# A change to a kernel

A Trainium2 kernel in Tile. Each change is traced through the code before it is run; then its result is given, and at the end why.

## The inputs

From the reference program:

~~~python
D_MODEL = 1024
BATCH = 1
SEQ = 256
DEPTH = 2
CHUNK = 64
Q_BLOCK = 128
N_A_LAYERS = (DEPTH + 1) // 2
N_B_LAYERS = DEPTH - N_A_LAYERS
A_HEADS = 16
A_HEAD_DIM = D_MODEL // A_HEADS
B_HEADS = 16
NOPE_DIM = 64
ROPE_DIM = 32
V_DIM = 64
Q_RANK = 768
KV_RANK = 256
ROPE_THETA = 10000.0
N_EXPERTS = 16
N_GROUPS = 4
EXPERTS_PER_GROUP = N_EXPERTS // N_GROUPS
GROUP_SCORE_TOP = 2
TOP_K = 2
D_EXPERT = 512
EPS = 1e-6
DEPTH_2 = 4
N_MIXERS = 3
N_RET = (DEPTH_2 + 2) // 3
N_MOBA = (DEPTH_2 + 1) // 3
N_DIFF = DEPTH_2 // 3
RET_HEADS = 4
RET_DK = D_MODEL // RET_HEADS
RET_DV = 2 * RET_DK
RET_CHUNK = 128
ROPE_BASE = 10000.0
ATTN_HEADS = 16
HEAD_DIM = D_MODEL // ATTN_HEADS
MOBA_BLOCK = 256
MOBA_TOPK = 3
MOBA_Q_CHUNK = 16
DIFF_HEADS = ATTN_HEADS // 2
DIFF_V_DIM = 2 * HEAD_DIM
ATTN_Q_BLOCK = 128
REL_BUCKETS = 32
REL_MAX_EXACT = REL_BUCKETS // 2
REL_MAX_DISTANCE = 1024
D_FF = 4 * D_MODEL
NEG = -1e30
_drawn_inputs = setup_inputs
def setup_inputs(seed=0):
    out = dict(first_inputs(seed))
    for name, value in second_inputs(seed + 1).items():
        if name != "x":
            out[name + "_2"] = value
    return out
def setup_inputs(seed=0):
    import zlib
    import numpy as np
    out = dict(_drawn_inputs(seed))
    spreads = {}
    factors = {'b_norm_g': 8.0,
     'b_q_norm_g': 8.0,
     'moba_q_norm_2': 8.0,
     'moba_k_norm_2': 8.0,
     'diff_q_norm_2': 8.0,
     'diff_k_norm_2': 8.0,
     'diff_subln_2': 22.395}
    for name, (base, spread) in spreads.items():
        noise = np.random.default_rng([zlib.crc32(name.encode()), seed]).standard_normal(out[name].shape)
        drawn = base * np.exp(spread * noise) if base else spread * noise
        out[name] = __import__('jax').numpy.asarray(drawn.astype(out[name].dtype))
    for name, factor in factors.items():
        out[name] = (out[name] * factor).astype(out[name].dtype)
    return out
~~~

## The kernel

This version passes the check below. Parts that the changes do not touch are left out, as marked.

~~~python
import math
from contextlib import ExitStack, contextmanager
import numpy as np
import concourse.bass as bass
import concourse.tile as tile
from concourse import mybir
from concourse._compat import with_exitstack
F32 = mybir.dt.float32
F32R = mybir.dt.float32r
BF = mybir.dt.bfloat16
I32 = mybir.dt.int32
AF = mybir.ActivationFunctionType
OP = mybir.AluOpType
AX = mybir.AxisListType
PSUM = bass.MemoryType.PSUM
D = 1024
S = 256
NT = S // 128
EPS = 1e-6
NEG = -1e30
UNIT = 2048
RAW = 5
PEM = ()
SPL=range(0,1000,3)
HL = 6
EARLY = 2
MF = {13: 2, 14: 2, 15: 4}
PLAN0=[0,0,3,5,0,0,1,0,0,0,7,1,1,0,0,0,1,1,4,2]
PLAN1 = [0, 0, 0, 0, 5, 0, 0, 5, 0, 0, 5, 5]
ORDER = "aggsduusd"
def shape_constants():
    f = np.float32
    p = np.arange(128)
    ident = np.eye(128, dtype=f)
    inv = f(10000.0) ** (-np.arange(0, 256, 2, dtype=f) / f(256))
    ang = (np.arange(S, dtype=f)[:, None] * inv[None, :].astype(f)).astype(f)
    cos, sin = np.cos(ang).T.astype(f), np.sin(ang).T.astype(f)
    dec = np.zeros((128, 4, S), np.float64)
    rel = np.arange(S)[None, :] - p[:, None]
    for h in range(4):
        lg = math.log(1.0 - 2.0 ** (-5.0 - h))
        dec[:, h] = np.where(rel >= 0, np.exp(np.maximum(rel, 0) * lg), 0.0) / 16.0
    tri = (p[:, None] <= p[None, :]).astype(f)
    stri = (p[:, None] < p[None, :]).astype(f)
    causal = np.where(p[:, None] >= p[None, :], 0.0, NEG).astype(f)
    chunk = np.where(p[:, None] // 64 >= p[None, :] // 64, 0.0, NEG).astype(f)
    ret = np.concatenate([cos, sin, dec.reshape(128, -1).astype(f)], axis=1)
    slot = np.broadcast_to(np.arange(64, dtype=f), (128, 64))
    fold = np.concatenate([np.eye(64, dtype=f)] * 2, axis=0)
    first = np.concatenate([tri, stri, causal, chunk, slot, fold, (p % 64)[:, None].astype(f)], axis=1)
    j = np.arange(384)
    dist = np.maximum(255 - j, 0)
    nf = np.maximum(dist, 1).astype(f)
    large = 16 + (np.log(nf / f(16)) / f(math.log(64.0)) * f(16)).astype(np.int32)
    bucket = np.where(dist < 16, dist, np.minimum(large, 31))
    oh = (bucket[None, :] == np.arange(32)[:, None]).astype(f)
    fut = np.zeros((32, 384), f)
    fut[:16, 256:] = NEG
    inv16 = f(10000.0) ** (-np.arange(16, dtype=f) / f(16))
    rope = np.zeros((32, 16), f)
    rope[:] = inv16
    narrow = np.concatenate([oh, fut, rope], axis=1)
    sel = np.zeros((16, 16, 128), f)
    for h in range(16):
        sel[h, h] = 1.0
    return {"ident": ident, "ret": ret, "first": first, "narrow": narrow,
            "sel": sel.reshape(16, 2048)}
class Net:
    def __init__(self, ctx, tc, I, C, out):
# ... lines 70 to 72 left out
        self.ph = "pre"
        self.nu = 0
        self.queue, self.plan = [], []
        self.finish = lambda: None
        self.one = e(tc.tile_pool(name="one", bufs=1))
        self.raw = e(tc.tile_pool(name="raw", bufs=RAW))
        self.hp = e(tc.tile_pool(name="hp", bufs=1))
        self.cm = e(tc.tile_pool(name="cm", bufs=2))
        self.sm = e(tc.tile_pool(name="sm", bufs=3))
        self.c = self.one.tile([128, 8], F32, name="c")
        nc.sync.dma_start(self.c, I["c"].rearrange("b (k p) -> p (b k)", p=128))
        self.ident = self.one.tile([128, 128], F32, name="ident")
        nc.sync.dma_start(self.ident, C["ident"])
        self.C = C
        self.x = self.one.tile([128, NT, D], F32, name="x")
    def bank(self, tag):
        return self.ps.tile([128, 512], F32, name="%s__%s_" % (tag, self.ph), tag=tag, bufs=self.banks[tag])
    def pacc(self):
        return self.bank("acc")
    def ppj(self):
        return self.bank("pj")
    def pat(self):
        return self.bank("at")
    def psc(self):
        return self.bank("sc")
    def load(self, ap, k, n):
        raw = self.raw.tile([128, UNIT], F32, name="raw", tag="raw")
        rv = raw[:, :k * n].rearrange("p (k n) -> p k n", k=k)
        self.nc.sync.dma_start(rv, ap)
        return rv
    def unit(self, ap, k, n):
        nc = self.nc
        r = self.load(ap, k, n).rearrange("p k n -> p (k n)")
        wh, wl = [], []
        step = max(1, self.part // n)
        for k0 in range(0, k, step):
            m = min(step, k - k0)
            h = self.hl.tile([128, self.part], F32R, name="wh", tag="wh")
            l = self.hl.tile([128, self.part], F32R, name="wl", tag="wl")
            p = r[:, k0 * n:(k0 + m) * n]
            nc.scalar.copy(h[:, :m * n], p)
            self.nu += 1
            eng = nc.gpsimd if self.nu in SPL else nc.vector
            eng.tensor_tensor(l[:, :m * n], p, h[:, :m * n].bitcast(F32), OP.subtract)
            wh += [h[:, i * n:i * n + n] for i in range(m)]
            wl += [l[:, i * n:i * n + n] for i in range(m)]
        return wh, wl
    def rows(self, w, k0, kn, c0, cn):
        return w[k0 * 128:(k0 + kn) * 128, c0:c0 + cn].rearrange("(k p) n -> p k n", p=128)
    def tok_mm(self, ps, hT, tok, unit, kn, k0, first, last):
        mm = self.nc.tensor.matmul
        hi, lo = hT
        wh, wl = unit
        t = slice(tok * 128, tok * 128 + 128)
        for k in range(kn):
            mm(ps, hi[:, k0 + k, t], wh[k], start=first and k == 0, stop=False)
            mm(ps, hi[:, k0 + k, t], wl[k], start=False, stop=False)
            mm(ps, lo[:, k0 + k, t], wh[k], start=False, stop=last and k == kn - 1)
    def feat_mm(self, ps, hT, unit, kn, c0, cn=128):
        mm = self.nc.tensor.matmul
        hi, lo = hT
        wh, wl = unit
        c = slice(c0, c0 + cn)
        for k in range(kn):
            mm(ps, wh[k][:, c], hi[:, k, :], start=k == 0, stop=False)
            mm(ps, wh[k][:, c], lo[:, k, :], start=False, stop=False)
            mm(ps, wl[k][:, c], hi[:, k, :], start=False, stop=k == kn - 1)
    def acc_mm(self, acc, aT, units, first, last):
        mm = self.nc.tensor.matmul
        hi, lo = aT
        n = len(units)
# ... lines 144 to 155 left out
    def to_T(self, src, dst, k0, tok, n=4, ident=None):
        nc = self.nc
        hi, lo = dst
        ps = self.pat()
        pv = ps.rearrange("p (k t) -> p k t", k=4)
        for k in range(n):
            nc.tensor.transpose(pv[:, k, :], src[:, k * 128:(k + 1) * 128], self.ident)
        d = hi[:, k0:k0 + n, tok * 128:tok * 128 + 128]
        nc.scalar.copy(d, pv[:, :n, :])
        nc.vector.tensor_tensor(lo[:, k0:k0 + n, tok * 128:tok * 128 + 128], pv[:, :n, :], d.bitcast(F32), OP.subtract)
    def new_hT(self, k=8, tag="hT"):
        hi = self.hp.tile([128, k, S], F32R, name="hTh", tag=tag + "h")
        lo = self.hp.tile([128, k, S], F32R, name="hTl", tag=tag + "l")
        return hi, lo
    def new_aT(self, k=4, bufs=2):
        hi = self.wk.tile([128, k, S], F32R, name="aTh", tag="aTh", bufs=bufs)
        lo = self.wk.tile([128, k, S], F32R, name="aTl", tag="aTl", bufs=bufs)
        return hi, lo
    @contextmanager
    def phase(self, name, **banks):
        self.ph = name.replace("_", "")
        self.banks = banks or dict(acc=4, pj=2, at=2)
        with self.tc.tile_pool(name=name, bufs=2, reuse_waits="tile") as p, \
                self.tc.tile_pool(name=name + "_ps", bufs=1, space=PSUM, reuse_waits="tile") as ps:
            self.wk, self.ps = p, ps
            yield
    def bcast_row(self, ap_row, n=D, tag="gb"):
        g = (self.gbs if tag == "gb" else self.wk).tile([128, n], F32, name="gb", tag=tag)
        self.nc.scalar.dma_start(g, bass.AP(tensor=ap_row.tensor, offset=ap_row.offset, ap=[[0, 128], [1, n]]))
        return g
    def rsqrt(self, v, n):
        nc = self.nc
        y = self.sm.tile([128, n], F32, name="rsy", tag="rsy%d" % n)
        a = self.sm.tile([128, n], F32, name="rsa", tag="rsa%d" % n)
        h = self.sm.tile([128, n], F32, name="rsh", tag="rsh%d" % n)
# ... lines 191 to 202 left out
    def rstd(self, srcs, n, scales=None):
# ... lines 204 to 206 left out
        ss = self.sm.tile([128, c, m], F32, name="ss", tag="ss%d_%d" % (c, m))
        for i, pieces in enumerate(srcs):
            for j, p in enumerate(pieces):
                junk = self.jk.tile([128, 512], F32, name="junk", tag="junk")
                w = p.shape[-1]
                nc.scalar.activation(junk[:, :w], p, AF.Square, accum_out=ss[:, i, j:j + 1])
        v = self.sm.tile([128, c], F32, name="var", tag="var%d" % c)
# ... lines 214 to 219 left out
    def prenorm(self, g_row):
        nc, x = self.nc, self.x
        gb = self.bcast_row(g_row)
        hT = self.new_hT()
        for tok in range(NT):
            for half in range(2):
                c = slice(half * 512, half * 512 + 512)
                xg = self.cm.tile([128, 512], F32, name="xg", tag="xg")
                nc.vector.tensor_tensor(xg, x[:, tok, c], gb[:, c], OP.mult)
                self.to_T(xg, hT, half * 4, tok)
        r = self.rstd([[x[:, tok, 0:512], x[:, tok, 512:1024]] for tok in range(NT)], D)
        return hT, r
    def add_x(self, acc, scale=None):
        nc, x = self.nc, self.x
        for tok in range(NT):
            for half in range(2):
                xs = x[:, tok, half * 512:half * 512 + 512]
                if scale is None:
                    nc.vector.tensor_tensor(xs, acc[tok][half], xs, OP.add)
                else:
                    nc.vector.scalar_tensor_tensor(xs, acc[tok][half], scale[:, tok:tok + 1], xs,
                                                   op0=OP.mult, op1=OP.add)
# ... lines 242 to 254 left out
    def heads(self, proj, mix, wo, gate=None):
        nc, x = self.nc, self.x
        aT = (self.wk.tile([128, 8, S], F32R, name="aTh", tag="aTh", bufs=1),
              self.wk.tile([128, 8, S], F32R, name="aTl", tag="aTl", bufs=1))
        def add(xs, ps, g):
            if gate is not None:
                t = self.cm.tile([128, 512], F32, name="xg", tag="xg").rearrange("p (t n) -> p t n", t=xs.shape[1])
                nc.vector.tensor_tensor(t, ps, g, OP.mult)
                ps = t
            nc.vector.tensor_tensor(xs, ps, xs, OP.add)
# ... lines 265 to 289 left out
    def new_acc(self):
        return [[self.pacc() for _ in range(2)] for _ in range(NT)]
    def mlp(self, i):
        with self.phase("mlp%d" % i):
            self._mlp(i)
    def _mlp(self, i):
        nc = self.nc
        hT, r = self.prenorm(self.I["norm2_2"][i])
        r2 = self.sm.tile([128, NT], F32, name="r2", tag="r2")
        nc.vector.tensor_tensor(r2, r, r, OP.mult)
        wu, wd = self.I["w_up_2"][i], self.I["w_down_2"][i]
        acc = self.new_acc()
        def up(c):
            aT = self.new_aT()
            for j in range(2):
# ... lines 305 to 308 left out
                rl = self.wk.tile([128, 512], F32, name="rl", tag="rl")
# ... lines 310 to 316 left out
        def down(c, aT):
            us = [self.unit(self.rows(wd, c * 4 + 2 * j, 2, 0, 1024), 2, 1024) for j in range(2)]
            self.acc_mm(acc, aT, us, c == 0, c == 7)
        def up_tok():
            aT = self.new_aT()
            us = [self.unit(self.rows(wu, 0, 8, j * 256, 256), 8, 256) for j in range(2)]
            for tok in range(NT):
                ps = self.ppj()
                for j in range(2):
                    self.tok_mm(ps[:, j * 256:j * 256 + 256], hT, tok, us[j], 8, 0, True, True)
                rl = self.wk.tile([128, 512], F32, name="rl", tag="rl")
                nc.scalar.activation(rl, ps, AF.Relu)
                nc.vector.tensor_tensor(rl, rl, rl, OP.mult)
                self.to_T(rl, aT, 0, tok)
            return aT
# ... lines 332 to 337 left out
    def retention(self, i, j):
        with self.phase("ret%d" % i):
            self._retention(i, j)
    def _retention(self, i, j):
        nc = self.nc
        const = self.wk.tile([128, 1536], F32, name="rconst", tag="rconst", bufs=1)
# ... lines 344 to 348 left out
        acc = self.new_acc()
        def rotary(c0):
# ... lines 351 to 355 left out
            a = self.wk.tile([128, 2, S], F32, name="rota", tag="rota")
            b = self.wk.tile([128, 2, S], F32, name="rotb", tag="rotb")
            o = self.wk.tile([128, 2, S], F32, name="rot", tag="rot", bufs=4)
# ... lines 359 to 363 left out
        def proj(h):
            v = self.wk.tile([128, NT, 512], F32, name="rv", tag="rv")
            g = self.wk.tile([128, NT, 512], F32, name="rg", tag="rg")
# ... lines 367 to 379 left out
        def mix(h, q, k, v, g):
# ... lines 381 to 385 left out
            sd = self.wk.tile([128, 384], F32, name="sd", tag="sd")
# ... lines 387 to 391 left out
            for tok in range(NT):
# ... lines 393 to 397 left out
                ss = self.sm.tile([128, 1], F32, name="oss", tag="oss")
                junk = self.jk.tile([128, 512], F32, name="junk", tag="junk")
# ... lines 400 to 403 left out
                og = self.wk.tile([128, 512], F32, name="og", tag="og")
# ... lines 405 to 407 left out
        def out(h, aT):
            us = [self.unit(self.rows(wo, h * 4 + 2 * m, 2, 0, 1024), 2, 1024) for m in range(2)]
            self.acc_mm(acc, aT, us, h == 0, h == 3)
# ... lines 411 to 414 left out
    def probs(self, q, k, bias, qb, scale=1.0):
# ... lines 416 to 424 left out
        rs = self.sm.tile([128, 2, 2], F32, name="rs", tag="rs")
        for s in range(2):
            p = self.wk.tile([128, 2, nk], F32, name="p", tag="p%d" % qb)
            mx = self.sm.tile([128, 2], F32, name="m", tag="m")
# ... lines 429 to 437 left out
    def flip(self, blocks):
        nc = self.nc
        pt = self.pat()
        n = len(blocks)
        for b, p in enumerate(blocks):
            nc.tensor.transpose(pt[:, b * 128:b * 128 + 128], p, self.ident)
        t = self.wk.tile([128, 512], F32, name="pT", tag="pT", bufs=2)
        nc.scalar.copy(t[:, :n * 128], pt[:, :n * 128])
        return [t[:, b * 128:b * 128 + 128] for b in range(n)]
    def attend(self, q, k, v, bias, qb, scale=1.0):
        nc = self.nc
        nb = qb + 1
        o = self.wk.tile([128, 256], F32, name="o", tag="o")
# ... lines 451 to 463 left out
    def make_bias(self):
        nc = self.nc
        n = self.mods.tile([32, 768], F32, name="narrow", tag="gate", bufs=1)
        nc.scalar.dma_start(n, self.C["narrow"][:, 0:768])
        self.dist = nc.dram_tensor("bias_by_distance", (16, 384), F32, kind="Internal").ap()
        self.bias = nc.dram_tensor("bias_rows", (16, 128, 385), F32, kind="Internal").ap()
        rb = self.b1.tile([32, 16], F32, name="rb", tag="rb")
        nc.scalar.dma_start(rb, self.I["rel_bias_2"])
        ps = self.pat()
        nc.tensor.matmul(ps[:16, :384], rb, n[:, 0:384], start=True, stop=True)
        r = self.b1.tile([16, 384], F32, name="bd", tag="bd")
        nc.vector.tensor_tensor(r, ps[:16, :384], n[:16, 384:768], OP.add)
        nc.scalar.dma_start(self.dist, r)
    def spread_bias(self):
        d = self.dist
        for g in range(4):
            self.nc.scalar.dma_start(self.bias[4 * g:4 * g + 4, :, 0:384],
                                     bass.AP(tensor=d.tensor, offset=d.offset + g * 4 * 384,
                                             ap=[[384, 4], [0, 128], [1, 384]]))
    def load_bias(self, g):
        t = self.wk.tile([128, 4, 256], F32, name="bias", tag="bias", bufs=3)
        self.nc.scalar.dma_start(t, bass.AP(tensor=self.bias.tensor, offset=self.bias.offset + g * 4 * 128 * 385 + 127,
                                            ap=[[384, 128], [128 * 385, 4], [1, 256]]))
        return t
    def head_gain(self, ap, factor):
        nc = self.nc
        g = self.sm.tile([128, 1], F32, name="hg", tag="hg")
        for s in range(2):
            nc.scalar.dma_start(g[s * 64:s * 64 + 64], ap.rearrange("(p o) -> p o", o=1))
        if factor != 1.0:
            nc.vector.tensor_scalar(g, g, factor, None, op0=OP.mult)
        return g
    def attn_layer(self, i, kind):
        with self.phase(kind, sc=4, pj=2, at=2):
            self._attn_layer(i, kind)
    def _attn_layer(self, i, kind):
        nc, I = self.nc, self.I
        diff = kind == "diff"
# ... lines 502 to 504 left out
        if diff:
# ... lines 506 to 508 left out
            pr = self.wk.tile([128, 2, 64], F32, name="lpr", tag="lam")
            nc.vector.tensor_tensor(pr, lv[:, :, 0, :], lv[:, :, 1, :], OP.mult)
            l2 = self.sm.tile([128, 2], F32, name="l2", tag="l2")
            nc.vector.tensor_reduce(l2, pr, AX.X, OP.add)
            nc.scalar.activation(l2, l2, AF.Exp)
            nlam = self.sm.tile([128, 1], F32, name="nlam", tag="nlam")
# ... lines 515 to 519 left out
        def proj(g):
# ... lines 521 to 524 left out
            ss = self.sm.tile([128, NT, 8], F32, name="qss", tag="qss")
            pss = []
            for tok in range(NT):
# ... lines 528 to 530 left out
                sq = self.wk.tile([128, 512], F32, name="sq", tag="sq")
                nc.scalar.activation(sq, ps, AF.Square, scale=r[:, tok:tok + 1])
                nc.vector.tensor_reduce(ss[:, tok, :], sq.rearrange("p (h d) -> p h d", d=64), AX.X, OP.add)
                qk = self.wk.tile([128, 512], F32, name="qk", tag="qk", bufs=4)
# ... lines 535 to 538 left out
            qT = self.wk.tile([128, 2, S], F32, name="qT", tag="qT", bufs=3)
            kT = self.wk.tile([128, 2, S], F32, name="kT", tag="kT", bufs=3)
# ... lines 541 to 551 left out
            v = self.wk.tile([128, NT, 256], F32, name="v", tag="v", bufs=3)
# ... lines 553 to 557 left out
        def mix(g, aT, qT, kT, v, bias):
            def q(h):
                return qT[h % 2 * 64:h % 2 * 64 + 64, h // 2, :]
            def k(h):
                return kT[h % 2 * 64:h % 2 * 64 + 64, h // 2, :]
            def bq(h, qb):
                return bias[:, h, 128 - qb * 128:256]
            for qb in range(NT):
                nb = qb + 1
                if diff:
                    o = self.wk.tile([128, 256], F32, name="o", tag="o")
# ... lines 569 to 580 left out
                    ss = self.sm.tile([128, 2], F32, name="dss", tag="dss")
                    for dh in range(2):
                        junk = self.jk.tile([128, 512], F32, name="junk", tag="junk")
# ... lines 584 to 595 left out
    def prepare(self):
        nc, I = self.nc, self.I
        nc.scalar.activation(self.c, self.c, AF.Silu)
        rows = self.b1.tile([128, 2, 128], F32, name="vrows", tag="vrows")
# ... lines 600 to 611 left out
        self.cols = self.b1.tile([128, 2, 128], F32, name="vcols", tag="vcols")
        ps = self.pat()
# ... lines 614 to 617 left out
        f = self.b1.tile([128, 641], F32, name="first", tag="first")
# ... lines 619 to 621 left out
        self.identb = self.b1.tile([16, 16], BF, name="identb", tag="identb")
        nc.vector.tensor_copy(self.identb, self.ident[0:16, 0:16])
        self.ones = self.b1.tile([128, 128], F32, name="ones", tag="ones")
        nc.vector.memset(self.ones, 1.0)
    def rope(self):
        nc, I = self.nc, self.I
        pi = self.b1.tile([128, NT], I32, name="pi", tag="pi")
        nc.scalar.dma_start(pi, I["positions"].rearrange("b (t p) -> p (b t)", p=128))
        pf = self.b1.tile([128, NT], F32, name="pf", tag="pf")
        nc.vector.tensor_copy(pf, pi)
        inv = self.b1.tile([128, 16], F32, name="inv", tag="inv")
        nc.scalar.dma_start(inv, bass.AP(tensor=self.C["narrow"].tensor, offset=self.C["narrow"].offset + 768,
                                         ap=[[0, 128], [1, 16]]))
        ang = self.b1.tile([128, NT, 16], F32, name="ang", tag="ang")
        n = self.b1.tile([128, NT, 16], F32, name="angn", tag="angn")
# ... lines 637 to 639 left out
        nc.vector.tensor_scalar(n, ang, 1.0 / (2 * math.pi), big, op0=OP.mult, op1=OP.add)
        nc.vector.tensor_scalar(n, n, big, None, op0=OP.subtract)
        c1 = 6.28125
        c2 = float((np.array([2 * math.pi - c1], np.float32).view(np.uint32) & np.uint32(0xfffff000)).view(np.float32)[0])
# ... lines 644 to 646 left out
        s = self.b1.tile([128, NT, 16], F32, name="hs", tag="hs")
# ... lines 648 to 651 left out
        self.rc = self.b1.tile([128, NT, 2, 16], F32, name="rc", tag="rc")
        self.rsn = self.b1.tile([128, NT, 2, 16], F32, name="rsn", tag="rsn")
# ... lines 654 to 656 left out
        nc.vector.tensor_scalar(self.rc, self.rc, 1.0, None, op0=OP.add)
    def column(self, name, k0):
        j, at = self.col[name]
        return self.cols[:, j, at + k0 // 128:at + k0 // 128 + 8]
    def mod(self, w, c0, bias, gain=None):
        nc = self.nc
        self.nmod += 1
        col = self.b1.tile([128, 8], F32, name="mod", tag="mod%d" % self.nmod)
        eng = nc.gpsimd if self.nmod in PEM else nc.vector
        spot = {}
        def step(u):
            half = u // 2
            r = self.load(self.rows(w, u % 2 * 4, 4, c0 + half * 512, 512), 4, 512)
            if u % 2 == 0:
                spot["acc"] = self.mods.tile([128, 512], F32, name="macc", tag="macc")
            acc = spot["acc"]
            for k in range(4):
                kk = u % 2 * 4 + k
                if kk == 0:
                    i = eng.tensor_scalar(acc, r[:, k, :], self.c[:, 0:1], None, op0=OP.mult)
                else:
                    i = eng.scalar_tensor_tensor(acc, r[:, k, :], self.c[:, kk:kk + 1], acc, op0=OP.mult,
                                                       op1=OP.add)
            with self.tc.issue_after(i.ins):
                self.finish()
            if u % 2:
                self.finish = lambda: total(acc, slice(4 * half, 4 * half + 4))
        def total(acc, c):
            self.finish = lambda: None
            ps = self.pat()
            for f in range(4):
                nc.tensor.matmul(ps[:, f:f + 1], acc[:, f * 128:f * 128 + 128], self.ones[:, 0:1], start=True, stop=True)
            self.mark = nc.vector.tensor_tensor(col[:, c], ps[:, 0:4], bias[:, c], OP.add).ins
            if gain is not None:
                nc.vector.scalar_tensor_tensor(col[:, c], col[:, c], 1.0, gain[:, c], op0=OP.add, op1=OP.mult)
        self.queue += [lambda u=u: step(u) for u in range(4)]
        return col
    def gate(self, col):
        nc = self.nc
        self.finish()
        ps = self.pat()
        nc.tensor.transpose(ps[0:8, 0:128], col, self.ident)
        row = self.b1.tile([8, 128], F32, name="mrow", tag="mrow")
        nc.vector.tensor_copy(row, ps[0:8, 0:128])
        g = self.mods.tile([128, D], F32, name="gate", tag="gate", bufs=1)
        for half in range(2):
            ps = self.pat()
            for k in range(4):
                kk = half * 4 + k
                nc.tensor.matmul(ps[:, k * 128:k * 128 + 128], self.ident[0:8, kk:kk + 1].to_broadcast([8, 128]), row,
                                 start=True, stop=True)
            nc.scalar.copy(g[:, half * 512:half * 512 + 512], ps)
        return g
    def spare(self):
        self.fill(self.plan.pop(0) if self.plan else 0)
    def fill(self, n=None):
        for _ in range(len(self.queue) if n is None else min(n, len(self.queue))):
            self.queue.pop(0)()
        if not self.queue:
            self.finish()
    def split_mod(self, hi, lo, ps, A, SH, k, both=False):
        nc = self.nc
        t = self.mods.tile([128, S], F32, name="hm", tag="hm", bufs=3)
        if len(hi.shape) == 3:
            t = t.rearrange("p (a b) -> p a b", a=hi.shape[1])
        nc.scalar.activation(hi, ps, AF.Identity, bias=SH[:, k:k + 1], scale=A[:, k:k + 1])
        if both:
            nc.scalar.activation(t, ps, AF.Identity, bias=SH[:, k:k + 1], scale=A[:, k:k + 1])
        else:
            nc.vector.tensor_scalar(t, ps, A[:, k:k + 1], SH[:, k:k + 1], op0=OP.mult, op1=OP.add)
        nc.vector.tensor_tensor(lo, t, hi.bitcast(F32), OP.subtract)
    def modnorm(self, A, SH, diag=None):
        nc, x = self.nc, self.x
        self.finish()
        if diag is None:
            r = self.rstd([[x[:, tok, 0:512], x[:, tok, 512:1024]] for tok in range(NT)], D)
            diag = self.b1.tile([128, NT, 128], F32, name="diag", tag="diag")
# ... lines 734 to 745 left out
    def add_gated(self, acc, G):
        nc, x = self.nc, self.x
        for tok in range(NT):
            for half in range(2):
                c = slice(half * 512, half * 512 + 512)
                t = self.cm.tile([128, 512], F32, name="xg", tag="xg")
                nc.vector.tensor_tensor(t, acc[tok][half], G[:, c], OP.mult)
                nc.vector.tensor_tensor(x[:, tok, c], x[:, tok, c], t, OP.add)
    def forgetting(self, A, SH, G):
        with self.phase("fgt", sc=4, pj=2, at=2):
            self._forgetting(A, SH, G)
    def _forgetting(self, A, SH, G):
# ... lines 758 to 760 left out
        wf = self.wk.tile([128, 8, 16], F32, name="wf", tag="wf", bufs=1)
        nc.scalar.dma_start(wf, self.rows(w, 0, 8, 3072, 16))
        bf = self.bcast_row(I["a_b_f"][0], 16, tag="bf")
        lf = self.wk.tile([128, NT, 16], F32, name="lf", tag="lf", bufs=1)
        ps = self.pat()
# ... lines 766 to 770 left out
        z = self.wk.tile([128, NT, 16], F32, name="z", tag="z", bufs=1)
# ... lines 772 to 777 left out
        ncum = self.wk.tile([16, S], F32, name="ncum", tag="ncum", bufs=1)
        ps = self.pat()
# ... lines 780 to 783 left out
        def proj(g):
            b0 = self.wk.tile([128, 4, 128], F32, name="b0", tag="b0")
            b1 = self.wk.tile([128, 4, S], F32, name="b1", tag="b1")
# ... lines 787 to 798 left out
            qT = self.wk.tile([128, 2, S], F32, name="qT", tag="qT")
            kT = self.wk.tile([128, 2, S], F32, name="kT", tag="kT")
# ... lines 801 to 808 left out
            v = self.wk.tile([128, NT, 256], F32, name="v", tag="v")
# ... lines 810 to 815 left out
        def mix(g, aT, qT, kT, v, b0, b1):
            for qb in range(NT):
                o = self.attend(lambda h: qT[h % 2 * 64:h % 2 * 64 + 64, h // 2, :],
                                lambda h: kT[h % 2 * 64:h % 2 * 64 + 64, h // 2, :],
                                lambda kb, h: v[:, kb, h * 64:h * 64 + 64],
                                lambda h, qb: (b1 if qb else b0)[:, h, :], qb)
                self.to_T(o, aT, 2 * g, qb, n=2)
        self.heads(proj, mix, wo, G)
    def turn(self, dst, src, cos, sin, shape):
        nc = self.nc
        a = self.wk.tile([128, 4, 2, 16], F32, name="ta", tag="ta")
        b = self.wk.tile([128, 4, 2, 16], F32, name="tb", tag="tb")
        n = shape[1]
        a, b = a[:, :n], b[:, :n]
        nc.vector.tensor_tensor(a, src, cos, OP.mult)
        nc.vector.tensor_tensor(b, src, sin, OP.mult)
        nc.vector.tensor_tensor(dst[:, :, 0, :], a[:, :, 0, :], b[:, :, 1, :], OP.subtract)
        nc.vector.tensor_tensor(dst[:, :, 1, :], a[:, :, 1, :], b[:, :, 0, :], OP.add)
    def latent(self, kvA, kvSH, A, SH, G):
        with self.tc.tile_pool(name="lat", bufs=1, reuse_waits="tile") as keep:
            with self.phase("lat_pre"):
                args = self._latents(keep, kvA, kvSH, A, SH)
            with self.phase("lat_heads", sc=4, pj=2, at=2):
                self._latent_heads(*args, G)
    def _latents(self, keep, kvA, kvSH, A, SH):
        nc, I = self.nc, self.I
        hT, diag = self.modnorm(kvA, kvSH)
        ckvT = (keep.tile([128, 2, S], F32R, name="ckh", tag="ckh"),
                keep.tile([128, 2, S], F32R, name="ckl", tag="ckl"))
        lg = self.bcast_row(I["kv_latent_g"], 256, tag="lg")
        us = [self.unit(self.rows(I["kv_w_down"], 4 * m, 4, 0, 288), 4, 288) for m in range(2)]
        kr = keep.tile([128, NT, 2, 16], F32, name="kr", tag="kr", bufs=1)
        cks = []
        for tok in range(NT):
# ... lines 850 to 852 left out
            ck = self.wk.tile([128, 288], F32, name="ck", tag="ck")
            nc.scalar.copy(ck, ps[:, :288])
            cks.append(ck)
            xg = self.cm.tile([128, 512], F32, name="xg", tag="xg")
# ... lines 857 to 866 left out
        for tok in range(NT):
# ... lines 868 to 870 left out
            cq = self.wk.tile([128, 768], F32, name="cq", tag="cq")
# ... lines 872 to 874 left out
        ps = self.ppj()
# ... lines 876 to 885 left out
    def _latent_heads(self, cqT, ckvT, rq, rkv, kr, G):
        nc, I = self.nc, self.I
        wuq, wup, wo = I["b_w_uq"][0], I["kv_w_up"], I["b_w_o"][0]
        mask = self.wk.tile([128, S], F32, name="lmask", tag="lmask", bufs=1)
        nc.vector.memset(mask[:, 0:128], 0.0)
        nc.vector.tensor_copy(mask[:, 128:256], self.chunk)
        def proj(g):
            uq = [self.unit(self.rows(wuq, 3 * m, 3, g * 384, 384), 3, 384) for m in range(2)]
            qT = self.wk.tile([96, 4, S], F32, name="qT", tag="qT")
            kT = self.wk.tile([96, 4, S], F32, name="kT", tag="kT")
            v = self.wk.tile([128, NT, 4, 64], F32, name="v", tag="v")
            def finish(src, dst, tok):
                pt = self.pat()
                for h in range(4):
                    nc.tensor.transpose(pt[0:96, h * 128:h * 128 + 128], src[:, h, :], self.ident)
                nc.scalar.copy(dst[:, :, tok * 128:tok * 128 + 128],
                               pt[0:96, :].rearrange("p (h t) -> p h t", h=4))
            for tok in range(NT):
# ... lines 904 to 906 left out
                qs = self.wk.tile([128, 4, 96], F32, name="qs", tag="qs")
# ... lines 908 to 914 left out
            for tok in range(NT):
# ... lines 916 to 918 left out
                ks = self.wk.tile([128, 4, 96], F32, name="qs", tag="qs")
# ... lines 920 to 926 left out
        def mix(g, aT, qT, kT, v):
            for qb in range(NT):
                o = self.attend(lambda h: qT[:, h, :], lambda h: kT[:, h, :], lambda kb, h: v[:, kb, h, :],
                                lambda h, qb: mask[:, 128 - qb * 128:256], qb, scale=96 ** -0.5)
                self.to_T(o, aT, 2 * g, qb, n=2)
        self.heads(proj, mix, wo, G)
    CAP = 64
    def route(self, outer, r, rwA, rb, rsh):
        nc, x = self.nc, self.x
        xT = outer.tile([128, 8, 512], F32, name="xT", tag="xgt")[:, :, 0:S]
        lg = self.wk.tile([128, NT, 16], F32, name="lg", tag="lg", bufs=1)
# ... lines 938 to 952 left out
        def t(name, *shape):
            return self.wk.tile([128, *shape], F32, name=name, tag=name, bufs=1)
# ... lines 955 to 958 left out
        def ranks(v, n, name):
            gt, eq, rk = t(name + "g", n, 4, 4), t(name + "e", n, 4, 4), t(name + "r", n, 4)
            me = v[:, :, :, None].to_broadcast([128, n, 4, 4])
            ot = v[:, :, None, :].to_broadcast([128, n, 4, 4])
            nc.vector.tensor_tensor(gt, ot, me, OP.is_gt)
            nc.vector.tensor_tensor(eq, ot, me, OP.is_equal)
            for i in range(4):
                if i:
                    nc.vector.tensor_tensor(gt[:, :, i, 0:i], gt[:, :, i, 0:i], eq[:, :, i, 0:i], OP.add)
            nc.vector.tensor_reduce(rk, gt, AX.X, OP.add)
            return rk
# ... lines 970 to 987 left out
    def router(self, layer, A, SH):
        nc, I = self.nc, self.I
        rw = self.b1.tile([128, 8, 16], F32, name="rw", tag="rw")
        nc.scalar.dma_start(rw, self.rows(I["router_w"], 0, 8, 0, 16))
        rb = self.b1.tile([128, 16], F32, name="rb1", tag="rb1")
        v = I["router_bias"]
        nc.scalar.dma_start(rb, bass.AP(tensor=v.tensor, offset=v.offset, ap=[[0, 128], [1, 16]]))
        rwA = self.b1.tile([128, 8, 16], F32, name="rwA", tag="rwA")
        nc.vector.tensor_tensor(rwA, rw, A[:, :, None].to_broadcast([128, 8, 16]), OP.mult)
        rsh = self.b1.tile([128, 16], F32, name="rsh", tag="rsh")
        ps = self.pat()
# ... lines 999 to 1001 left out
        return rwA, rb, rsh
    def moe(self, layer, A, SH, G, router):
        nc = self.nc
        hh, hl = [t.rearrange("p k t -> p (k t)").rearrange("p (t d) -> p t d", t=NT) for t in self.new_hT()]
        with self.phase("moe%d" % layer):
            over, most, G = self._moe(layer, A, SH, G, router, hh, hl)
            n = nc.values_load(most, min_val=0, max_val=S)
        with self.tc.If(n > self.CAP):
            with self.phase("over%d" % layer):
                self._overflow(layer, A, SH, G, hh, hl, over)
    def _moe(self, layer, A, SH, G, router, hh, hl):
        nc, I, x = self.nc, self.I, self.x
        CAP = self.CAP
# ... lines 1015 to 1017 left out
        self.wk = pre.enter_context(self.tc.tile_pool(name="moe_route", bufs=2, reuse_waits="tile"))
        wg, wu, wd = I["exp_w_gate"][layer], I["exp_w_up"][layer], I["exp_w_down"][layer]
        warm = self.sm.tile([128, 1], F32, name="warm", tag="warm")
# ... lines 1021 to 1030 left out
        ps = self.pat()
# ... lines 1032 to 1036 left out
        comb = outer.tile([128, NT, 16], F32, name="combk", tag="combk", bufs=1)
        nc.vector.tensor_copy(comb, comb_)
        most = self.sm.tile([1, 1], I32, name="most", tag="most", bufs=2)
        nc.vector.tensor_reduce(most, ps[0:1, 32:48], AX.X, OP.max)
        pos = outer.tile([128, NT, 16], F32, name="pos", tag="pos", bufs=1)
# ... lines 1042 to 1044 left out
        over = self.sm.tile([128, NT, 16], F32, name="over", tag="over", bufs=2)
        nc.vector.scalar_tensor_tensor(over, pos, float(CAP) - 0.5, comb, op0=OP.is_gt, op1=OP.mult)
        ps = self.pat()
        for tok in range(NT):
            nc.tensor.transpose(ps[0:16, tok * 128:tok * 128 + 128], pos[:, tok, :], self.ident)
        posT = outer.tile([16, S], BF, name="posT", tag="posT", bufs=1)
        nc.vector.tensor_copy(posT, ps[0:16, 0:S])
        pre.close()
        self.wk = outer
        mm = nc.tensor.matmul
        def gather(g, bank=self.pat):
            oh = self.wk.tile([128, NT, 4, CAP], F32R, name="oh", tag="oh", bufs=1)
            xg = self.wk.tile([128, 8, 4, 2 * CAP], F32R, name="xgt", tag="xgt")
            back = self.wk.tile([128, 4, S], F32R, name="back", tag="back")
            cs = self.wk.tile([128, 4], F32, name="cs", tag="cs")
# ... lines 1060 to 1085 left out
            for e in range(4):
                for s in range(2):
                    for tok in range(NT):
                        mm(ps[s * CAP:s * CAP + CAP, e:e + 1], oh[:, tok, e, :].bitcast(F32),
                           comb[:, tok, 4 * g + e:4 * g + e + 1], start=tok == 0, stop=tok == 1)
            nc.vector.tensor_copy(cs, ps[:, 0:4])
        def up(e, w, res, units=()):
            xg = sent[e // 4][0]
            ps = self.ppj()
            for m in range(2):
                wh, wl = units[m] if m < len(units) else self.unit(self.rows(w[e], 4 * m, 4, 0, 512), 4, 512)
                for k in range(4):
                    mm(ps, xg[:, 4 * m + k, e % 4, :], wh[k], start=m == 0 and k == 0, stop=False)
                    mm(ps, xg[:, 4 * m + k, e % 4, :], wl[k], start=False, stop=m == 1 and k == 3)
                if m == 0:
                    yield
            t = self.wk.tile([128, 512], F32, name="gu", tag="gu", bufs=3)
            nc.scalar.copy(t, ps)
            res.append(t)
            yield
        def act(e, gu):
            ps = self.pat()
            pv = ps.rearrange("p (j f c) -> p j f c", j=2, f=4)
            for j in range(2):
                for f in range(4):
                    mm(pv[:, j, f, :], gu[j][:, f * 128:f * 128 + 128], self.fold, start=True, stop=True)
            sg = self.wk.tile([128, 4, CAP], F32, name="sg", tag="sg")
            nc.scalar.activation(sg, pv[:, 0], AF.Silu)
            nc.vector.tensor_tensor(sg, pv[:, 1], sg, OP.mult)
            a = self.wk.tile([128, 2, 2, CAP], F32R, name="a", tag="a")
            nc.scalar.copy(a[:, :, 0, :], sg[:, 0:2, :])
            nc.vector.tensor_tensor(a[:, :, 1, :], sg[:, 0:2, :], a[:, :, 0, :].bitcast(F32), OP.subtract)
            return a.rearrange("p f s c -> p f (s c)"), sg
        def down(e, av):
            av, sg = av
            _, back, cs = sent[e // 4]
            wh, wl = self.unit(self.rows(wd[e], 0, 2, 0, 1024), 2, 1024)
            wf = self.load(self.rows(wd[e], 2, 2, 0, 1024), 2, 1024)
            for half in range(2):
                c = slice(half * 512, half * 512 + 512)
                ps = self.pat()
                mm(ps, av[:, 0, :], wh[0][:, c], start=True, stop=False)
                for k in range(2):
                    mm(ps[0:CAP, :], sg[:, 2 + k, :], wf[:, k, c], start=False, stop=False)
                mm(ps, av[:, 0, :], wl[0][:, c], start=False, stop=False)
                mm(ps, av[:, 1, :], wh[1][:, c], start=False, stop=False)
                mm(ps, av[:, 1, :], wl[1][:, c], start=False, stop=True)
                dh = self.wk.tile([128, 512], F32R, name="dh", tag="dh")
                dl = self.wk.tile([128, 512], F32R, name="dl", tag="dl")
                w1 = cs[:, e % 4:e % 4 + 1]
                nc.scalar.mul(dh, ps, w1)
                nc.vector.scalar_tensor_tensor(dl, ps, w1, dh.bitcast(F32), op0=OP.mult, op1=OP.subtract)
                for tok in range(NT):
                    b = back[:, e % 4, tok * 128:tok * 128 + 128]
                    mm(acc[tok][half], b, dh, start=e == 0, stop=False)
                    mm(acc[tok][half], b, dl, start=False, stop=e == 15)
                yield
        sent = []
        steps = gather(0, self.pacc)
        last = next(steps)
        with self.tc.issue_after(last.ins):
# ... lines 1147 to 1151 left out
            for _ in up(0, wu, cur):
                pass
        acc = self.new_acc()
        for e in range(16):
            if e % 4 == 0 and e < 12:
                steps = gather(e // 4 + 1)
            nxt = []
# ... lines 1159 to 1161 left out
            for o in ORDER:
                if o == "a":
                    parts["d"] = down(e, act(e, cur))
                else:
                    next(parts[o], None)
            if e == 14:
                G = self.gate(G)
            self.fill(MF.get(e, 0))
            cur = nxt
        self.add_gated(acc, G)
        return over, most, G
    def _overflow(self, layer, A, SH, G, hh, hl, over):
        nc, I, x = self.nc, self.I, self.x
        hT = (self.wk.tile([128, 8, S], F32R, name="oTh", tag="oTh", bufs=1),
              self.wk.tile([128, 8, S], F32R, name="oTl", tag="oTl", bufs=1))
        for k in range(8):
            ps = self.pat()
            for tok in range(NT):
                for j, src in enumerate((hh, hl)):
                    nc.tensor.matmul(ps[:, tok * 128:tok * 128 + 128], src[:, tok, k * 128:k * 128 + 128].bitcast(F32),
                                     self.ident, start=j == 0, stop=j == 1)
            self.split_mod(hT[0][:, k, :], hT[1][:, k, :], ps[:, 0:256], A, SH, k)
        cols = nc.dram_tensor("over_%d" % layer, (16, 128, NT), F32, kind="Internal").ap()
        for tok in range(NT):
# ... lines 1186 to 1188 left out
        self.raw = self.hl = one.enter_context(self.tc.tile_pool(name="over_w%d" % layer, bufs=1))
        self.part = UNIT
        wg, wu, wd = I["exp_w_gate"][layer], I["exp_w_up"][layer], I["exp_w_down"][layer]
        with self.tc.For_i(0, 16, 1) as e:
            col = self.wk.tile([128, NT], F32, name="col", tag="col", bufs=1)
            nc.sync.dma_start(col, cols[bass.ds(e, 1)].rearrange("o p t -> p (o t)"))
            def rows(w, k0, kn, c0, cn):
                v = w[bass.ds(e, 1), k0 * 128:(k0 + kn) * 128, c0:c0 + cn]
                return v.rearrange("o (k p) n -> p (o k) n", p=128)
            aT = self.new_aT(4, 1)
            for j in range(2):
# ... lines 1200 to 1206 left out
                sg = self.wk.tile([128, 512], F32, name="sg", tag="sg", bufs=1)
# ... lines 1208 to 1216 left out
            for tok in range(NT):
                for half in range(2):
                    c = slice(half * 512, half * 512 + 512)
                    t = self.wk.tile([128, 512], F32, name="ot", tag="ot", bufs=1)
# ... lines 1221 to 1225 left out
    def final_norm(self):
        nc, x = self.nc, self.x
        gb = self.bcast_row(self.I["final_norm_g"])
        r = self.rstd([[x[:, tok, 0:512], x[:, tok, 512:1024]] for tok in range(NT)], D)
        for tok in range(NT):
            nc.vector.scalar_tensor_tensor(x[:, tok], x[:, tok], r[:, tok:tok + 1], gb, op0=OP.mult, op1=OP.mult)
    def first_block(self):
        I = self.I
        with self.tc.tile_pool(name="hl1", bufs=HL) as self.hl, self.tc.tile_pool(name="b1", bufs=1) as b1, \
                self.tc.tile_pool(name="mods", bufs=2) as mods, self.tc.tile_pool(name="jk1", bufs=1) as self.jk:
# ... lines 1236 to 1238 left out
            self.finish = lambda: None
            self.nmod = 0
            self.plan = list(PLAN0)
            def layer(i, j, gain=None):
                return self.mod(I["w_mod"][i], j * D, self.column("b_mod", (6 * i + j) * D), gain)
            with self.phase("start"):
                self.prepare()
                ffn = [self.column("ffn_norm_g", i * D) for i in range(2)]
                SH = layer(0, 0)
                A = layer(0, 1, self.column("a_norm_g", 0))
                self.queue = [self.queue[i] for i in (0, 1, 4, 5, 2, 3, 6, 7)]
                self.fill()
                self.make_bias()
                self.finish()
            def rope():
                with self.tc.issue_after(self.mark):
                    self.rope()
            def router(i):
                self.finish()
                spot.append(self.router(i, A1, SH1))
            G = layer(0, 2)
            SH1 = layer(0, 3)
            A1 = layer(0, 4, gain=ffn[0])
            self.queue.append(lambda: router(0))
            spot = []
            self.queue.append(rope)
            G1 = layer(0, 5)
            kSH = self.mod(I["kv_w_mod"], 0, self.column("kv_b_mod", 0))
            kA = self.mod(I["kv_w_mod"], D, self.column("kv_b_mod", D), self.column("kv_norm_g", 0))
            self.forgetting(A, SH, G)
            if getattr(self, 'stop', 0) == 'mix0':
                return
            SH = layer(1, 0)
            A = layer(1, 1, gain=self.column("b_norm_g", 0))
# ... lines 1273 to 1275 left out
            G = layer(1, 2)
            SH1 = layer(1, 3)
            A1 = layer(1, 4, gain=ffn[1])
            self.queue.append(lambda: router(1))
            G1 = layer(1, 5)
            self.plan = list(PLAN1)
            self.latent(kA, kSH, A, SH, G)
            if getattr(self, 'stop', 0) == 'mix1':
                return
# ... lines 1285 to 1287 left out
            with self.phase('fin'), self.tc.tile_pool(name="gbf", bufs=1) as self.gbs:
                self.final_norm()
    def second_block(self):
        with self.tc.tile_pool(name="hl2", bufs=3) as self.hl, \
                self.tc.tile_pool(name="gbs", bufs=2) as self.gbs, self.tc.tile_pool(name="jk2", bufs=1) as self.jk:
            self.part = UNIT
            self.retention(0, 0)
            self.mlp(0)
            self.attn_layer(1, "moba")
            self.mlp(1)
            self.attn_layer(2, "diff")
            self.mlp(2)
            self.retention(3, 1)
            self.mlp(3)
    def load_x(self, ap):
        self.nc.scalar.dma_start(self.x, ap.rearrange("b (t p) d -> p (b t) d", p=128))
    def store_x(self):
        self.nc.sync.dma_start(self.out.rearrange("b (t p) d -> p (b t) d", p=128), self.x)
@with_exitstack
def kernel_body(ctx, tc, I, C, out):
    net = Net(ctx, tc, I, C, out)
    net.load_x(I["x"])
    net.first_block()
    net.second_block()
    net.store_x()
def kernel(**inputs):
# ... lines 1314 to 1317 left out
    def take(name, a):
        a = np.ascontiguousarray(a)
        arrays[f"in_{name}_dram"] = a
        return nc.dram_tensor(f"in_{name}_dram", a.shape, mybir.dt.from_np(a.dtype), kind="ExternalInput").ap()
    I = {name: take(name, a) for name, a in inputs.items()}
    C = {name: take("const_" + name, a) for name, a in shape_constants().items()}
    out = nc.dram_tensor("out_0_dram", (1, S, D), F32, kind="ExternalOutput").ap()
# ... lines 1325 to 1329 left out
~~~

## The check

Each version is built for the chip and then run in the instruction-level simulator with its race detector on. The run must end, and the outputs must be finite and agree with the reference within bounds. A version can fail by a data race, a semaphore race, a deadlock, NaN or inf, wrong values, a read of memory that it has not written, or a refusal by the build. The simulator fills memory that was never written with NaN and refuses most reads of bytes that still belong to an earlier tile. Tile gives a tile its slot at its first write; tiles of one tag take their slots in the order in which the code first writes them, while other ready work may be reordered; a deadlock over slots is found when the kernel is built. The race detector takes semaphore waits and drains, with what follows from them, as order. Queue order serves between TensorE's matmuls and transposes, except in the row-tile case below; on another engine it does not order a compute instruction's write after an earlier compute instruction's read, whatever the distance. It also counts as data races, when nothing orders them, two engines on one PSUM bank and 32-partition quadrant, reads included; two matmuls from different row tiles of one tiling mode into one bank and quadrant; and two Pool instructions in which different Q7 cores both read or both write the same 16 partitions, the cores being counted from each operand's start partition. A wait on an engine's compute instruction covers its earlier compute instructions. Most reads of SBUF or PSUM bytes last written under another tensor's name are refused, padding included.

## Change 1, to the kernel above

~~~diff
--- before.py
+++ after.py
@@ -20,12 +20,13 @@
 NEG = -1e30
 UNIT = 2048
 RAW = 5
-PEM = ()
-SPL=range(0,1000,3)
+SPL = {'fgt': (1, 0), 'latpre': (1, 0), 'moe0': (10, 2, 7), 'moe1': (10, 2, 7), 'moba': (1, 0), 'diff': (1, 0)}
 HL = 6
 EARLY = 2
-MF = {13: 2, 14: 2, 15: 4}
-PLAN0=[0,0,3,5,0,0,1,0,0,0,7,1,1,0,0,0,1,1,4,2]
+DF = False
+MF = {13: 2, 14: 2}
+LEFT = [99, 0]
+PLAN0 = [2, 2, 2, 0, 0, 1, 2, 1, 1, 3, 2, 1, 1, 0, 1, 1, 0, 3, 1, 2]
 PLAN1 = [0, 0, 0, 0, 5, 0, 0, 5, 0, 0, 5, 5]
 ORDER = "aggsduusd"
 def shape_constants():
@@ -112,7 +113,8 @@
             p = r[:, k0 * n:(k0 + m) * n]
             nc.scalar.copy(h[:, :m * n], p)
             self.nu += 1
-            eng = nc.gpsimd if self.nu in SPL else nc.vector
+            sh = SPL.get(self.ph, ())
+            eng = nc.gpsimd if sh and self.nu % sh[0] in sh[1:] else nc.vector
             eng.tensor_tensor(l[:, :m * n], p, h[:, :m * n].bitcast(F32), OP.subtract)
             wh += [h[:, i * n:i * n + n] for i in range(m)]
             wl += [l[:, i * n:i * n + n] for i in range(m)]
@@ -662,7 +664,6 @@
         nc = self.nc
         self.nmod += 1
         col = self.b1.tile([128, 8], F32, name="mod", tag="mod%d" % self.nmod)
-        eng = nc.gpsimd if self.nmod in PEM else nc.vector
         spot = {}
         def step(u):
             half = u // 2
@@ -673,9 +674,9 @@
             for k in range(4):
                 kk = u % 2 * 4 + k
                 if kk == 0:
-                    i = eng.tensor_scalar(acc, r[:, k, :], self.c[:, 0:1], None, op0=OP.mult)
+                    i = nc.vector.tensor_scalar(acc, r[:, k, :], self.c[:, 0:1], None, op0=OP.mult)
                 else:
-                    i = eng.scalar_tensor_tensor(acc, r[:, k, :], self.c[:, kk:kk + 1], acc, op0=OP.mult,
+                    i = nc.vector.scalar_tensor_tensor(acc, r[:, k, :], self.c[:, kk:kk + 1], acc, op0=OP.mult,
                                                        op1=OP.add)
             with self.tc.issue_after(i.ins):
                 self.finish()
@@ -1112,21 +1113,29 @@
             sg = self.wk.tile([128, 4, CAP], F32, name="sg", tag="sg")
             nc.scalar.activation(sg, pv[:, 0], AF.Silu)
             nc.vector.tensor_tensor(sg, pv[:, 1], sg, OP.mult)
-            a = self.wk.tile([128, 2, 2, CAP], F32R, name="a", tag="a")
-            nc.scalar.copy(a[:, :, 0, :], sg[:, 0:2, :])
-            nc.vector.tensor_tensor(a[:, :, 1, :], sg[:, 0:2, :], a[:, :, 0, :].bitcast(F32), OP.subtract)
+            m = 4 if DF else 2
+            a = self.wk.tile([128, m, 2, CAP], F32R, name="a", tag="a")
+            nc.scalar.copy(a[:, :, 0, :], sg[:, 0:m, :])
+            nc.vector.tensor_tensor(a[:, :, 1, :], sg[:, 0:m, :], a[:, :, 0, :].bitcast(F32), OP.subtract)
             return a.rearrange("p f s c -> p f (s c)"), sg
         def down(e, av):
             av, sg = av
             _, back, cs = sent[e // 4]
             wh, wl = self.unit(self.rows(wd[e], 0, 2, 0, 1024), 2, 1024)
-            wf = self.load(self.rows(wd[e], 2, 2, 0, 1024), 2, 1024)
+            if DF:
+                whb, wlb = self.unit(self.rows(wd[e], 2, 2, 0, 1024), 2, 1024)
+            else:
+                wf = self.load(self.rows(wd[e], 2, 2, 0, 1024), 2, 1024)
             for half in range(2):
                 c = slice(half * 512, half * 512 + 512)
                 ps = self.pat()
                 mm(ps, av[:, 0, :], wh[0][:, c], start=True, stop=False)
                 for k in range(2):
-                    mm(ps[0:CAP, :], sg[:, 2 + k, :], wf[:, k, c], start=False, stop=False)
+                    if DF:
+                        mm(ps, av[:, 2 + k, :], whb[k][:, c], start=False, stop=False)
+                        mm(ps, av[:, 2 + k, :], wlb[k][:, c], start=False, stop=False)
+                    else:
+                        mm(ps[0:CAP, :], sg[:, 2 + k, :], wf[:, k, c], start=False, stop=False)
                 mm(ps, av[:, 0, :], wl[0][:, c], start=False, stop=False)
                 mm(ps, av[:, 1, :], wh[1][:, c], start=False, stop=False)
                 mm(ps, av[:, 1, :], wl[1][:, c], start=False, stop=True)
@@ -1167,6 +1176,8 @@
             if e == 14:
                 G = self.gate(G)
             self.fill(MF.get(e, 0))
+            if e == 15:
+                self.fill(LEFT[layer])
             cur = nxt
         self.add_gated(acc, G)
         return over, most, G
@@ -1265,11 +1276,12 @@
             G1 = layer(0, 5)
             kSH = self.mod(I["kv_w_mod"], 0, self.column("kv_b_mod", 0))
             kA = self.mod(I["kv_w_mod"], D, self.column("kv_b_mod", D), self.column("kv_norm_g", 0))
+            SH2 = layer(1, 0)
+            A2 = layer(1, 1, gain=self.column("b_norm_g", 0))
             self.forgetting(A, SH, G)
             if getattr(self, 'stop', 0) == 'mix0':
                 return
-            SH = layer(1, 0)
-            A = layer(1, 1, gain=self.column("b_norm_g", 0))
+            SH, A = SH2, A2
             self.moe(0, A1, SH1, G1, spot[0])
             if getattr(self, 'stop', 0) == 'moe0':
                 return
~~~

### Trace

1. The diff, hunk by hunk.
 - Constants: `PEM` goes; `SPL` becomes a table keyed by phase name; `DF`, `LEFT` are new; `MF` loses 15; `PLAN0` is rewritten.
 - `unit`: chooses the engine that writes `wl` (tag `wl`, pool `hl`).
 - `mod`: `eng` becomes `nc.vector`; touches tag `macc`.
 - `act`/`down`: `DF` branches; tags `a`, `wh`, `wl`, `raw`, and an `at` bank.
 - `_moe` loop: `self.fill(LEFT[layer])` at `e == 15`.
 - `first_block`: `layer(1, 0)` and `layer(1, 1)` are queued before `forgetting`, as `SH2`, `A2`.

2. Keys of `SPL`. `phase` sets `self.ph = name.replace("_", "")`, so "lat_pre" gives `latpre`, "fgt" gives `fgt`, and "moe0", "moba", "diff" are unchanged. For `(1, 0)`, `self.nu % 1` is 0 and `sh[1:]` is `(0,)`, so every unit goes to GpSimd. For `(10, 2, 7)`, nu = 1 goes to VectorE, 2 to GpSimd, 7 to GpSimd, 10 to VectorE. For `mlp0`, `ret0`, `latheads`, `over0`, `SPL.get` returns `()`, and the `sh and` test stops before the modulo. No index error and no division by zero can arise.

3. Is the moved subtract legal on GpSimd? `eng.tensor_tensor(l[:, :m * n], p, h[:, :m * n].bitcast(F32), OP.subtract)` has p in `raw`, h and l in `hl`, all SBUF pools. The Trainium skill's PSUM page bars GpSimd from PSUM; no operand is there. All three start at partition 0, so core k serves partitions 16k to 16k+15 of each. Two successive subtracts give each core the same share, so different cores do not meet on one 16-partition group. Each subtract reads h, which ScalarE wrote: a cross-engine dependency on a tile, for which Tile emits the wait. The old set `range(0,1000,3)` already put this instruction form on Pool, with the same dtypes.

4. Could the slower engine strand slots of `wl` or `raw`? The chain is load, ScalarE copy, Pool subtract, matmul. Each link depends only on instructions written earlier, and `raw` (5 slots) is freed by the copy and the subtract. Wherever units are consumed in order, a subtract for slot n+6 of `wl` waits for matmuls on `wl` n, which precede it in the code. The numbers of slots and the code order of the tiles are unchanged by the engine choice; only speed moves.

5. `mod`. With `PEM = ()`, `self.nmod in PEM` was false for every nmod, so `eng` was VectorE. The new lines issue the same instructions, and `issue_after(i.ins)` still names a VectorE instruction. Nothing remains that reads `PEM` or `eng` in the printed parts.

6. `DF` is False. `m` is 2, so `a` keeps shape [128, 2, 2, 64], and `sg[:, 0:m, :]` equals the old `0:2`. In `down` the else branch loads `wf`, and the inner loop takes the else matmul. `whb` and `wlb` are never named at run time. The rearranges see the same shapes. This hunk emits the same program.

7. Queue totals. After `start`, the queue is empty. New entries in order: G 4 (items 1-4), SH1 to 8, A1 to 12, router 13, rope 14, G1 to 18, kSH to 22, kA to 26, SH2 to 30, A2 to 34. The new `PLAN0` accumulates 2, 4, 6, 6, 6, 7, 9, 10, 11, 14, 16, 17, 18, 18, 19, 20, 20, 23, 24, 26. The old one accumulates 0, 0, 3, 8, 8, 8, 9, 9, 9, 9, 16, 17, 18, 18, 18, 18, 19, 20, 24, 26. Both end at 26, which is the last step of kA; 8 remain for `moe0`.

8. Is each product ready for its reader? G's four steps end at spare 2, against spare 4 before; `gate` calls `self.finish()` first, which runs a pending `total`. Router is item 13, popped at spare 10, against spare 11 before, so `spot[0]` exists no later than it did. The closure reads `A1, SH1` at the pop, and both names are rebound only after `moe(0, ...)`. Rope is item 14, in the same spare; its `self.mark` has been set by earlier `total` calls. G1 ends at spare 13, as before. The positions of `spare` are in lines left out, but none of these is later than before.

9. What of the pending `finish` at the end of `forgetting`? Formerly `if not self.queue: self.finish()` ran kA's last `total` there. Now 8 items remain, so that `total` stays pending with its `acc` in one of two `macc` slots. During e = 0 to 12, `self.fill(0)` pops nothing and the queue is not empty. At e = 13, step u = 0 of SH2 writes the second `macc` slot, then calls the pending `total`, which reads the first. Step u = 1 reuses `spot["acc"]` and leaves its own total pending. At e = 14, `gate(G)` is called before the fill and runs that total through `self.finish()`; then steps u = 2 and 3 take the freed slot. At most two `macc` tiles live at once. kA's column is not read by any printed line before `latent`.

10. Does that late `total` find a free PSUM bank at e = 13? It takes `self.pat()`, tag `at`, two banks, on the current `self.ps` of phase `moe0`. The two nexts of `parts["d"]` have both passed their yield, so each half's copy out of `ps` is already written in the code. `act` has finished with its bank. Gathers start at e = 0, 4, 8 only, and `sent[3]` is used by `up` for e = 12 before this point. So the late total waits only on earlier readers. It writes `ps[:, 0:4]` with complete single matmuls and `start=True` each; disjoint columns, nothing accumulating.

11. The ending in `moe0`. Four items remain at e = 15 (A2). `MF.get(15, 0)` is 0; the following `fill(99)` takes `min(99, 4)` = 4 and then runs `finish`. Old `MF[15]` took the same 4. If left-out code had drained the queue earlier, `min` would give 0. For layer 1 the items are 4+4+4+1+4 = 17 and `PLAN1` sums to 20; `LEFT[1]` = 0, an empty fill. `LEFT` has both indices.

12. Moved names. `SH2` and `A2` are mods 9 and 10, the numbers the old calls had, so tags `mod9`, `mod10` in `b1` are unchanged. `forgetting(A, SH, G)` still receives layer 0's `A`, `SH`; `SH, A = SH2, A2` comes after it. The columns are written by SH2's and A2's totals before the latent layer is entered.

13. Could an earlier spare open a third `at` bank in `fgt`? Spare 1 runs u = 0, 1 with a no-op `finish`; no bank. Spare 2 runs u = 2, whose `finish` takes a bank. Spares 2 and 6 are among the places that formerly popped nothing. `total` writes and reads its bank at once. Only a caller holding both `at` banks across a spare could close a cycle, and those lines are left out; no printed line does so.

14. Weighing. Work counts, column names and arithmetic match; only engine and placement differ. The riskiest new access is kA's postponed `total`, closed by `bufs=2` of `mods` and by step u = 0 calling `self.finish()` right after its own writes. The forecast is that the check passes, with a remaining doubt over the unseen spare positions.

Verdict before the run: it passes the check (chance of passing: 88 in 100).

### Result

The version passed the check.

## Why change 1 passed

A near version read memory that it had not written, or went out of bounds:

~~~text
RuntimeError: Attempt to read data for sbuf tensor mod_2046 (id: 287) accessed memory that's uninitialized
~~~

From that version to this one (the hunks that bear on the fault; 3 others are left out):

~~~diff
--- before.py
+++ after.py
@@ -21,9 +21,11 @@
 UNIT = 2048
 RAW = 5
-SPL = {'fgt': (1, 0)}
+SPL = {'fgt': (1, 0), 'latpre': (1, 0), 'moe0': (10, 2, 7), 'moe1': (10, 2, 7), 'moba': (1, 0), 'diff': (1, 0)}
 HL = 6
 EARLY = 2
-MF = {13: 2, 14: 2, 15: 4}
-PLAN0 = [2, 2, 2, 0, 0, 1, 2, 1, 1, 3, 2, 1, 1, 0, 1, 1, 0, 3, 0, 2]
+DF = False
+MF = {13: 2, 14: 2}
+LEFT = [99, 0]
+PLAN0 = [2, 2, 2, 0, 0, 1, 2, 1, 1, 3, 2, 1, 1, 0, 1, 1, 0, 3, 1, 2]
 PLAN1 = [0, 0, 0, 0, 5, 0, 0, 5, 0, 0, 5, 5]
 ORDER = "aggsduusd"
@@ -1167,4 +1177,6 @@
                 G = self.gate(G)
             self.fill(MF.get(e, 0))
+            if e == 15:
+                self.fill(LEFT[layer])
             cur = nxt
         self.add_gated(acc, G)
@@ -1265,9 +1277,10 @@
             kSH = self.mod(I["kv_w_mod"], 0, self.column("kv_b_mod", 0))
             kA = self.mod(I["kv_w_mod"], D, self.column("kv_b_mod", D), self.column("kv_norm_g", 0))
+            SH2 = layer(1, 0)
+            A2 = layer(1, 1, gain=self.column("b_norm_g", 0))
             self.forgetting(A, SH, G)
             if getattr(self, 'stop', 0) == 'mix0':
                 return
-            SH = layer(1, 0)
-            A = layer(1, 1, gain=self.column("b_norm_g", 0))
+            SH, A = SH2, A2
             self.moe(0, A1, SH1, G1, spot[0])
             if getattr(self, 'stop', 0) == 'moe0':
~~~

The most fragile place is the queue count. A `mod` column is complete only when its four steps and both `total` calls have run, and `_latents` is entered with `kA` and layer 1's `SH`, `A`.

In the near version `PLAN0` sums to 25. The queue through `kA` holds 26 items, so one is left. `layer(1, 0)` and `layer(1, 1)` then add 8, making 9. `MF` pops 2+2+4 = 8, which leaves the last step of `A`, so `col[:, 4:8]` has no writer before use. The next pops are those of `PLAN1`, which opens with four zeros; its `spare` calls stand in left-out lines. The message says `mod_2046` is uninitialized; it does not say which column, so `A` is likely.

In this version the eighteen-to-twenty tail is `3, 1, 2`, so `PLAN0` sums to 26. `SH2` and `A2` are queued first, giving 34, and 8 remain. `MF` takes 4, then `self.fill(LEFT[layer])` with 99 takes the other 4 and, the queue being empty, runs `finish`. By the count, either the restored 1 or the 99, put alone into the near version, would suffice (not run separately); in this version, whose `MF` drops `15: 4`, the 99 is needed. The older kernel was protected by the sum 26 and `15: 4`.

That the read of unwritten bytes is refused here comes from the message; the counts come from the code.

On a chip. No chip run of this version is shown, and a pass in the simulator leaves that open.

The trace in hindsight. Steps 7, 11 and 12 decided it: 26 popped of 34, then 2+2+4, so `A2` is written before `latent`. Step 5 is false in "Nothing remains that reads `PEM` or `eng` in the printed parts": `unit` still has `eng.tensor_tensor(l[:, :m * n]`; only `mod` lost it. Step 4's "slot n+6 of `wl`" is wrong for `moba` and `diff`, whose pool `hl2` has `bufs=3`, so the distance there is 3. The other recounted numbers hold. Steps 8 and 13 rested on `spare` positions in left-out lines; the pass settles the doubt about a slot deadlock there.

To carry over. When a change re-times deferred work by pop counts, sum the pops against the queued items up to each consumer, and check that the last item and its pending `finish` run before the first read.
